# Pool mixer rework: token-major window sums with integer bands, a 32×32 vector turn into channel layout, the last group mix moved inside the first output product, and the PSUM banks re-divided

A Trainium2 kernel in Tile, reviewed for correctness before it was run.

## The reference

~~~python
import math
import jax, jax.numpy as jnp
from jax import lax
import numpy as np
D_MODEL = 2048
BATCH = 1
SEQ = 256
DEPTH = 2
N_HEADS = 32
N_KV_GROUPS = 4
HEADS_PER_GROUP = N_HEADS // N_KV_GROUPS
D_K = 96
D_V = 64
CMP_BLOCK = 32
CMP_STRIDE = 16
CMP_HIDDEN = 256
SLC_BLOCK = 64
N_SLC = 16
WINDOW = 512
Q_BLOCK = 128
N_BUCKETS = 32
MAX_DISTANCE = 128
POOL_WINDOWS = (2, 4, 8, 16)
N_POOL_GROUPS = len(POOL_WINDOWS)
POOL_GROUP = D_MODEL // N_POOL_GROUPS
D_FF = -(-8 * D_MODEL // (3 * 256)) * 256
EPS = 1e-6
NEG_INF = -1e30
FORCE_SCORE = 1e9
N_NSA_LAYERS = (DEPTH + 1) // 2
N_POOL_LAYERS = DEPTH // 2
Q_WIDTH = N_HEADS * D_K
K_WIDTH = N_KV_GROUPS * D_K
V_WIDTH = N_KV_GROUPS * D_V
GATE_WIDTH = 3 * N_HEADS
NSA_SPLITS = (Q_WIDTH, K_WIDTH, V_WIDTH, K_WIDTH, V_WIDTH, K_WIDTH, V_WIDTH, GATE_WIDTH)
NSA_PROJ = sum(NSA_SPLITS)
kernel_name = 'nsa_pool_interleaved_hybrid'
def rms_norm(x, g):
    x32 = x.astype(jnp.float32)
    y = x32 * lax.rsqrt(jnp.mean(x32 * x32, axis=-1, keepdims=True) + EPS)
    return (y * g.astype(jnp.float32)).astype(x.dtype)
def rel_bucket(dist):
    n = jnp.maximum(dist, 0)
    max_exact = N_BUCKETS // 2
    nf = jnp.maximum(n, 1).astype(jnp.float32)
    large = max_exact + (jnp.log(nf / max_exact) / math.log(MAX_DISTANCE / max_exact)
                         * (N_BUCKETS - max_exact)).astype(jnp.int32)
    large = jnp.minimum(large, N_BUCKETS - 1)
    return jnp.where(n < max_exact, n, large)
def masked_softmax(logits, valid):
    p = jax.nn.softmax(jnp.where(valid, logits, NEG_INF), axis=-1)
    return p * valid
def compress(kv, pos, w1, b1, w2):
    B, S, G, dh = kv.shape
    chunks = kv.reshape(B, S // CMP_STRIDE, CMP_STRIDE, G, dh)
    blocks = jnp.concatenate([chunks[:, :-1], chunks[:, 1:]], axis=2)
    blocks = blocks + pos[None, None, :, None, :]
    nc = blocks.shape[1]
    flat = blocks.transpose(0, 1, 3, 2, 4).reshape(B, nc, G, CMP_BLOCK * dh)
    hid = jax.nn.gelu(flat @ w1 + b1)
    return hid @ w2
def selection_overlap(n_cmp, n_slc):
    i = jnp.arange(n_cmp)[:, None]
    j = jnp.arange(n_slc)[None, :]
    ratio = SLC_BLOCK // CMP_STRIDE
    diff = i - ratio * j
    w = jnp.zeros((n_cmp, n_slc), jnp.float32)
    for n in range(CMP_BLOCK // CMP_STRIDE):
        w = w + ((diff + n >= 0) & (diff + n < ratio)).astype(jnp.float32)
    return w
def nsa_mixer(h, w_in, pos_k, pos_v, ck_w1, ck_b1, ck_w2, cv_w1, cv_b1, cv_w2, w_out, rel_bias):
    B, S, _ = h.shape
    G, HG = N_KV_GROUPS, HEADS_PER_GROUP
    proj = h @ w_in
    offs = []
    acc = 0
    for wdt in NSA_SPLITS[:-1]:
        acc += wdt
        offs.append(acc)
    q, k_c, v_c, k_s, v_s, k_w, v_w, g = jnp.split(proj, offs, axis=-1)
    q = q.reshape(B, S, G, HG, D_K) * (D_K ** -0.5)
    gates = jax.nn.sigmoid(g).reshape(B, S, 3, G, HG)
    k_cmp = compress(k_c.reshape(B, S, G, D_K), pos_k, ck_w1, ck_b1, ck_w2)
    v_cmp = compress(v_c.reshape(B, S, G, D_V), pos_v, cv_w1, cv_b1, cv_w2)
    n_cmp = k_cmp.shape[1]
    n_slc = S // SLC_BLOCK
    n_sel = min(N_SLC, n_slc)
    cmp_end = jnp.arange(n_cmp) * CMP_STRIDE + CMP_BLOCK - 1
    overlap = selection_overlap(n_cmp, n_slc)
    k_sb = k_s.reshape(B, n_slc, SLC_BLOCK, G, D_K).transpose(0, 3, 1, 2, 4)
    v_sb = v_s.reshape(B, n_slc, SLC_BLOCK, G, D_V).transpose(0, 3, 1, 2, 4)
    k_wp = jnp.pad(k_w.reshape(B, S, G, D_K), ((0, 0), (WINDOW, 0), (0, 0), (0, 0)))
    v_wp = jnp.pad(v_w.reshape(B, S, G, D_V), ((0, 0), (WINDOW, 0), (0, 0), (0, 0)))
    tbl = rel_bias.astype(jnp.float32).reshape(N_BUCKETS, G, HG)
    tbl_g = tbl.transpose(1, 0, 2)
    b_ix = jnp.arange(B)[:, None, None, None]
    g_ix = jnp.arange(G)[None, :, None, None]
    j_ix = jnp.arange(n_slc)
    def block(qb):
        q0 = qb * Q_BLOCK
        t = q0 + jnp.arange(Q_BLOCK)
        qblk = lax.dynamic_slice_in_dim(q, q0, Q_BLOCK, axis=1)
        gblk = lax.dynamic_slice_in_dim(gates, q0, Q_BLOCK, axis=1)
        dist_c = t[:, None] - cmp_end[None, :]
        valid_c = dist_c >= 0
        logit_c = (jnp.einsum('bqghd,bngd->bghqn', qblk, k_cmp).astype(jnp.float32)
                   + tbl[rel_bucket(dist_c)].transpose(2, 3, 0, 1))
        p_c = masked_softmax(logit_c, valid_c)
        o_c = jnp.einsum('bghqn,bngd->bqghd', p_c.astype(v_cmp.dtype), v_cmp)
        imp = jnp.einsum('bghqn,nj->bgqj', p_c, overlap)
        cur = (t // SLC_BLOCK)[:, None]
        forced = (j_ix[None, :] == 0) | (j_ix[None, :] == cur) | (j_ix[None, :] == cur - 1)
        imp = jnp.where(forced, FORCE_SCORE, imp)
        imp = jnp.where(j_ix[None, :] > cur, -1.0, imp)
        _, idx = lax.top_k(imp, n_sel)
        k_sel = k_sb[b_ix, g_ix, idx]
        v_sel = v_sb[b_ix, g_ix, idx]
        pos_s = idx[..., None] * SLC_BLOCK + jnp.arange(SLC_BLOCK)
        dist_s = t[None, None, :, None, None] - pos_s
        valid_s = (dist_s >= 0).reshape(B, G, 1, Q_BLOCK, n_sel * SLC_BLOCK)
        bias_s = tbl_g[g_ix[..., None], rel_bucket(dist_s)].transpose(0, 1, 5, 2, 3, 4)
        logit_s = (jnp.einsum('bqghd,bgqktd->bghqkt', qblk, k_sel).astype(jnp.float32) + bias_s)
        logit_s = logit_s.reshape(B, G, HG, Q_BLOCK, n_sel * SLC_BLOCK)
        p_s = masked_softmax(logit_s, valid_s)
        o_s = jnp.einsum('bghqn,bgqnd->bqghd', p_s.astype(v_sel.dtype),
                         v_sel.reshape(B, G, Q_BLOCK, n_sel * SLC_BLOCK, D_V))
        k_blk = lax.dynamic_slice_in_dim(k_wp, q0, Q_BLOCK + WINDOW, axis=1)
        v_blk = lax.dynamic_slice_in_dim(v_wp, q0, Q_BLOCK + WINDOW, axis=1)
        s = q0 - WINDOW + jnp.arange(Q_BLOCK + WINDOW)
        dist_w = t[:, None] - s[None, :]
        valid_w = (s[None, :] >= 0) & (dist_w >= 0) & (dist_w < WINDOW)
        logit_w = (jnp.einsum('bqghd,bkgd->bghqk', qblk, k_blk).astype(jnp.float32)
                   + tbl[rel_bucket(dist_w)].transpose(2, 3, 0, 1))
        p_w = masked_softmax(logit_w, valid_w)
        o_w = jnp.einsum('bghqk,bkgd->bqghd', p_w.astype(v_blk.dtype), v_blk)
        return (gblk[:, :, 0, :, :, None] * o_c + gblk[:, :, 1, :, :, None] * o_s
                + gblk[:, :, 2, :, :, None] * o_w)
    outs = lax.map(block, jnp.arange(S // Q_BLOCK))
    o = outs.transpose(1, 0, 2, 3, 4, 5).reshape(B, S, N_HEADS * D_V)
    return o @ w_out
def pool_mixer(h, w_in, w_grp, scale, w_out):
    B, S, D = h.shape
    u = (h @ w_in).astype(jnp.float32)
    cs = jnp.pad(jnp.cumsum(u, axis=1), ((0, 0), (1, 0), (0, 0)))
    t = jnp.arange(S)
    groups = []
    for gi, w in enumerate(POOL_WINDOWS):
        lo, hi = gi * POOL_GROUP, (gi + 1) * POOL_GROUP
        start = jnp.maximum(t + 1 - w, 0)
        total = cs[:, 1:, lo:hi] - cs[:, start, lo:hi]
        cnt = (t + 1 - start).astype(jnp.float32)
        groups.append(total / cnt[None, :, None] - u[:, :, lo:hi])
    pooled = jnp.stack(groups, axis=2)
    mixed = jnp.einsum('bsgc,gcd->bsgd', pooled, w_grp.astype(jnp.float32)).reshape(B, S, D)
    mixed = (mixed * scale.astype(jnp.float32)).astype(h.dtype)
    return mixed @ w_out
def swiglu(h, w_gu, w_down):
    gu = h @ w_gu
    gate, up = gu[..., :D_FF], gu[..., D_FF:]
    return (jax.nn.silu(gate) * up) @ w_down
def _normal(key, shape, scale):
    return jax.random.normal(key, shape, jnp.float32) * scale
def setup_inputs(seed: int = 0) -> dict:
    key = jax.random.key(seed)
    ks = jax.random.split(key, 24)
    A, P = N_NSA_LAYERS, N_POOL_LAYERS
    return {
        'x': _normal(ks[0], (BATCH, SEQ, D_MODEL), 1.0),
        'norm_mix': 1.0 + _normal(ks[1], (DEPTH, D_MODEL), 0.02),
        'norm_ffn': 1.0 + _normal(ks[2], (DEPTH, D_MODEL), 0.02),
        'norm_final': 1.0 + _normal(ks[3], (D_MODEL,), 0.02),
        'rel_bias': _normal(ks[4], (N_BUCKETS, N_HEADS), 0.2),
        'nsa_w_in': _normal(ks[5], (A, D_MODEL, NSA_PROJ), D_MODEL ** -0.5),
        'nsa_pos_k': _normal(ks[6], (A, CMP_BLOCK, D_K), 0.1),
        'nsa_pos_v': _normal(ks[7], (A, CMP_BLOCK, D_V), 0.1),
        'nsa_ck_w1': _normal(ks[8], (A, CMP_BLOCK * D_K, CMP_HIDDEN), (CMP_BLOCK * D_K) ** -0.5),
        'nsa_ck_b1': _normal(ks[9], (A, CMP_HIDDEN), 0.01),
        'nsa_ck_w2': _normal(ks[10], (A, CMP_HIDDEN, D_K), CMP_HIDDEN ** -0.5),
        'nsa_cv_w1': _normal(ks[11], (A, CMP_BLOCK * D_V, CMP_HIDDEN), (CMP_BLOCK * D_V) ** -0.5),
        'nsa_cv_b1': _normal(ks[12], (A, CMP_HIDDEN), 0.01),
        'nsa_cv_w2': _normal(ks[13], (A, CMP_HIDDEN, D_V), CMP_HIDDEN ** -0.5),
        'nsa_w_out': _normal(ks[14], (A, N_HEADS * D_V, D_MODEL), (N_HEADS * D_V) ** -0.5),
        'pool_w_in': _normal(ks[15], (P, D_MODEL, D_MODEL), D_MODEL ** -0.5),
        'pool_w_grp': _normal(ks[16], (P, N_POOL_GROUPS, POOL_GROUP, POOL_GROUP), POOL_GROUP ** -0.5),
        'pool_scale': 1.0 + _normal(ks[17], (P, D_MODEL), 0.1),
        'pool_w_out': _normal(ks[18], (P, D_MODEL, D_MODEL), D_MODEL ** -0.5),
        'ffn_w_gu': _normal(ks[19], (DEPTH, D_MODEL, 2 * D_FF), D_MODEL ** -0.5),
        'ffn_w_down': _normal(ks[20], (DEPTH, D_FF, D_MODEL), D_FF ** -0.5),
    }
def reference(x, norm_mix, norm_ffn, norm_final, rel_bias, nsa_w_in, nsa_pos_k, nsa_pos_v,
              nsa_ck_w1, nsa_ck_b1, nsa_ck_w2, nsa_cv_w1, nsa_cv_b1, nsa_cv_w2, nsa_w_out,
              pool_w_in, pool_w_grp, pool_scale, pool_w_out, ffn_w_gu, ffn_w_down):
    for i in range(DEPTH):
        h = rms_norm(x, norm_mix[i])
        li = i // 2
        if i % 2 == 0:
            x = x + nsa_mixer(h, nsa_w_in[li], nsa_pos_k[li], nsa_pos_v[li],
                              nsa_ck_w1[li], nsa_ck_b1[li], nsa_ck_w2[li],
                              nsa_cv_w1[li], nsa_cv_b1[li], nsa_cv_w2[li],
                              nsa_w_out[li], rel_bias)
        else:
            x = x + pool_mixer(h, pool_w_in[li], pool_w_grp[li], pool_scale[li], pool_w_out[li])
        h = rms_norm(x, norm_ffn[i])
        x = x + swiglu(h, ffn_w_gu[i], ffn_w_down[i])
    return rms_norm(x, norm_final)
_drawn_inputs = setup_inputs
def setup_inputs(seed=0):
    import zlib
    import numpy as np
    out = dict(_drawn_inputs(seed))
    spreads = {}
    factors = {'norm_mix': 3.778,
     'norm_ffn': 2.997,
     'norm_final': 8.66,
     'nsa_pos_k': 8.0,
     'nsa_ck_b1': 25.108,
     'nsa_cv_b1': 32.206,
     'nsa_pos_v': 3.08}
    for name, (base, spread) in spreads.items():
        noise = np.random.default_rng([zlib.crc32(name.encode()), seed]).standard_normal(out[name].shape)
        drawn = base * np.exp(spread * noise) if base else spread * noise
        out[name] = __import__('jax').numpy.asarray(drawn.astype(out[name].dtype))
    for name, factor in factors.items():
        out[name] = (out[name] * factor).astype(out[name].dtype)
    return out
~~~

## The kernel before

This version passed the check below.

Parts that the change does not touch are left out, as marked.

~~~python
import math
from contextlib import ExitStack
from itertools import chain
import numpy as np
import concourse.bass as bass
import concourse.tile as tile
from concourse import mybir
from concourse.masks import make_identity
F32 = mybir.dt.float32
F32R = mybir.dt.float32r
AF = mybir.ActivationFunctionType
OP = mybir.AluOpType
AX = mybir.AxisListType
P = 128
D = 2048
S = 256
KC = D // P
NH = 32
G = 4
HG = NH // G
DK = 96
DV = 64
CB = 32
CS = 16
CH = 256
NC = S // CS - 1
DFF = 5632
FT = DFF // P
EPS = 1e-6
NEG = -1e30
WINDOWS = (2, 4, 8, 16)
GROUPS = (3, 2, 1, 0)
BEHIND = 2
BLK = 1024
VG = 304
QT = NH // 4 * 3
VPAD = (2 * G + 1) * DV
KQ = CS // 4
N5 = 512
NJ = D // N5
FJ = DFF // N5
F1 = 3 * P
XW = S + F1
GC = G * CS
_c = 0
COLS = {}
for _n, _w in (
    ("g_mix1", KC), ("g_ffn0", KC), ("g_ffn1", KC), ("scale", KC), ("b1k", 2),
    ("b1v", 2), ("posk", 6 * KQ), ("posv", CS), ("w2k", 2 * DK), ("w2v", 2 * DV),
    ("valid", 2 * CS), ("tbl", NH), ("onehot", S),
# ... lines 51 to 53 left out
NSMALL = _c
def nsa_pool_trunk(ctx, tc, first, xn, small, band, gfin, w_qk, w_vg, w1k, w1v, w_o,
                   p_in, p_grp, p_out, gu, down, out):
    nc = tc.nc
    ctx.enter_context(nc.allow_non_contiguous_dma(reason="overlapping rows of the bias"))
    cst = ctx.enter_context(tc.tile_pool(name="cst", bufs=1))
    wp = ctx.enter_context(tc.tile_pool(name="wp", bufs=3))
    xgp = ctx.enter_context(tc.tile_pool(name="xgp", bufs=1))
    tmp = ctx.enter_context(tc.tile_pool(name="tmp", bufs=2))
    mm = ctx.enter_context(tc.tile_pool(name="mm", bufs=2, space=bass.MemoryType.PSUM))
    RAW, SPL = 5, 3
    OFF = 24
    stream = []
    def blocks(w, width, sizes, off=0):
        k0 = 0
        for n in sizes:
            stream.append((w[:, k0 * width:(k0 + n) * width], n * width, off))
            k0 += n
    def tiles(w, n, sizes):
# ... lines 73 to 75 left out
    VB = (3, 3, 3, 3, 2, 2)
    mark = len(stream)
    blocks(w_vg[0], VG, VB)
    blocks(w_vg[1], VG, VB)
    large = stream[mark:]
    del stream[mark:]
    blocks(w1k, CH, (4,) * 6)
    blocks(w1v, CH, (4,) * 4)
    for i, b in enumerate(large):
        stream.insert(mark + 2 * i + 1, b)
    tiles(w_qk[8:], QT, (8, 8))
    def wide(w, n, kc):
        for j in range(n):
            blocks(w[j], N5, (2,) * (kc // 2))
    wide(w_o, NJ, KC)
    wide(gu[0], 2 * FJ, KC)
    wide(down[0], NJ, FT)
    for i, g in enumerate(GROUPS):
        wide(p_in[g:g + 1], 1, KC)
        if i:
            blocks(p_grp[GROUPS[i - 1]], BLK, (1, 1), OFF)
    blocks(p_grp[GROUPS[-1]], BLK, (1, 1), OFF)
    wide(p_out, NJ, KC)
    wide(gu[1], 2 * FJ, KC)
    wide(down[1], NJ, FT)
    PARK = KC // 4
    parked = {}
    tail = stream[-PARK:]
    del stream[-PARK:]
    last = len(stream) - (NJ * FT // 2 - PARK)
    for i, b in enumerate(tail):
        parked[last + 8 + 9 * i] = i
        stream.insert(last + 8 + 9 * i, b)
    raws, parts = {}, {}
    state = {"dma": 0, "split": 0, "used": 0, "acc": 0, "more": None, "turn": 4}
    def emit_dma(b):
        src, n, _ = stream[b]
        t = wp.tile([P, BLK], F32, name="wraw", bufs=RAW)
        nc.sync.dma_start(t[:, :n], src)
        raws[b] = t
    def split_tiles(off):
        return [wp.tile([P, BLK + 64], F32R, name=n, bufs=SPL)[:, off:off + BLK]
                for n in ("whi", "wlo")]
    def emit_split(b):
        _, n, off = stream[b]
        t = raws.pop(b)
        if b in parked:
            for c in range(2):
                hi, lo = xg[4 * parked[b] + 2 * c:4 * parked[b] + 2 * c + 2]
                w = t[:, c * N5:(c + 1) * N5]
                nc.scalar.activation(hi, w, AF.Copy)
                nc.vector.tensor_tensor(lo, w, hi.bitcast(F32), op=OP.subtract)
            return
        hi, lo = split_tiles(off)
        nc.scalar.activation(hi[:, :n], t[:, :n], AF.Copy)
        state["lo"] = nc.vector.tensor_tensor(lo[:, :n], t[:, :n], hi[:, :n].bitcast(F32),
                                              op=OP.subtract).ins
        parts[b] = (hi, lo)
    def ahead(b):
        while state["split"] < min(len(stream), b + SPL):
            while state["dma"] <= state["split"]:
                emit_dma(state["dma"])
                state["dma"] += 1
            emit_split(state["split"])
            state["split"] += 1
        while state["dma"] < min(len(stream), b + RAW):
            emit_dma(state["dma"])
            state["dma"] += 1
    later = []
    def some(n=None):
        with tc.issue_after(state["lo"]):
            for f in later[:n]:
                f()
        del later[:n]
    def next_block(beside=0):
        while True:
            b = state["used"]
            ahead(b)
            state["used"] += 1
            if b not in parked:
                some(beside)
                return parts.pop(b)
    def bank(own=False):
        i = state["acc"]
        state["acc"] += 1
        if state["more"] is None or own or i % state["turn"] == 0:
            return mm.tile([P, 512], F32, name="acc")
        return state["more"].tile([P, 512], F32, name="acc")
    def product(ps, hi, lo, x, first, last):
        nc.tensor.matmul(ps, hi, x[:, :S], start=first, stop=False)
        nc.tensor.matmul(ps, hi, x[:, S:], start=False, stop=False)
        nc.tensor.matmul(ps, lo, x[:, :S], start=False, stop=last)
    def gemm(rhs, sizes=(8, 8)):
        ps = bank()[:, :S]
        k, n = 0, sum(sizes)
        for s in sizes:
            hi, lo = next_block()
            for i in range(s):
                product(ps, hi[:, i * P:(i + 1) * P], lo[:, i * P:(i + 1) * P], rhs[k],
                        k == 0, k == n - 1)
                k += 1
        return ps
    def wide_gemm(rhs, own=False, apart=0, beside=0):
        ps = [bank(own) for _ in range(2)]
        n = len(rhs)
        def step(k, hi, lo, t):
            xa, xb = (rhs[k][:, a * S + t * P:a * S + (t + 1) * P] for a in range(2))
            nc.tensor.matmul(ps[t], xa, hi, start=k == 0, stop=False)
            nc.tensor.matmul(ps[t], xa, lo, start=False, stop=False)
            nc.tensor.matmul(ps[t], xb, hi, start=False, stop=k == n - 1)
        for k in range(n - apart):
            if k % 2 == 0:
                w = next_block(beside)
            for t in range(2):
                step(k, *(a[:, k % 2 * N5:(k % 2 + 1) * N5] for a in w), t)
        some()
        for t in range(2):
            for i in range(apart):
                step(n - apart + i, *xg[2 * i:2 * i + 2], t)
        return ps
    sm = cst.tile([P, NSMALL], F32, name="sm")
    eps = cst.tile([P, 1], F32, name="eps")
    def col(name, i=None, p=P):
        a, b = COLS[name]
        return sm[:p, a:b] if i is None else sm[:p, a + i:a + i + 1]
    ident = cst.tile([P, P], F32, name="ident")
    make_identity(nc, ident)
    ones = cst.tile([P, P + P // 4], F32, name="ones")[:, :P]
    nc.vector.memset(ones, 1.0)
    nc.scalar.activation(eps, ones[:, 0:1], AF.Copy, scale=EPS)
    xg = [xgp.tile([P, 2 * S], F32R, name=f"xg{c}") for c in range(KC)]
    rst = xgp.tile([P, S], F32, name="rst")
    rcol = xgp.tile([P, 2], F32, name="rcol")
    def spread(c, x, gain):
        f = col(gain, c) if isinstance(gain, str) else gain
        nc.scalar.activation(xg[c][:, :S], x, AF.Copy, scale=f)
        nc.vector.scalar_tensor_tensor(xg[c][:, S:], x, f, xg[c][:, :S].bitcast(F32),
                                       op0=OP.mult, op1=OP.subtract)
    def row_factors(*accs):
        ps = bank()[:, :2]
        for t in range(2):
            for i, a in enumerate(accs):
                nc.tensor.matmul(ps[:, t:t + 1], a[:, t * P:(t + 1) * P], ones[:, 0:1],
                                 start=i == 0, stop=i == len(accs) - 1)
        a = tmp.tile([P, 2], F32, name="na")
        t = tmp.tile([P, 2], F32, name="nt")
        nc.scalar.activation(t, ps, AF.Sqrt, scale=1.0 / D, bias=eps)
        nc.vector.tensor_scalar(a, ps, 1.0 / D, EPS, op0=OP.mult, op1=OP.add)
        nc.vector.reciprocal(rcol, t)
        nc.vector.scalar_tensor_tensor(t, rcol, -0.5, rcol, op0=OP.mult, op1=OP.mult)
        nc.vector.tensor_tensor(t, t, a, op=OP.mult)
        nc.vector.scalar_tensor_tensor(rcol, t, 1.5, rcol, op0=OP.add, op1=OP.mult)
        ps = bank()[:, :S]
        for t in range(2):
            nc.tensor.transpose(ps[:, t * P:(t + 1) * P], rcol[:, t:t + 1].to_broadcast([P, P]),
                                ident)
        return ps
    def norm(*accs):
        nc.scalar.activation(rst, row_factors(*accs), AF.Copy)
    at = ctx.enter_context(ExitStack())
    ap = at.enter_context(tc.tile_pool(name="ap", bufs=1, reuse_waits="tile"))
    kt = {a: ap.tile([DK, G, 528], F32R, name=f"kt{a}") for a in "hl"}
    v0 = {a: ap.tile([P, 2, VPAD], F32R, name=f"v0{a}") for a in "hl"}
    v1 = ap.tile([P, 2, VPAD], F32, name="v1")
    vc = ap.tile([6 * CS, G, P], F32R, name="vc")
    gall = ap.tile([P, 6 * NH], F32, name="gall")
    gates = gall[:, :4 * NH].rearrange("p (h k) -> p h k", k=4)
    gatec = gall[:, 4 * NH:].rearrange("p (t h) -> p t h", t=2)
    rq = ap.tile([P, 2], F32, name="rq")
    def values(t):
        return t[:, DV:].rearrange("p (g z d) -> p g z d", g=G, z=2)[:, :, 0, :]
    skew = tc.dram_tile([NH, 528], F32, name="skew")
    with tc.tile_pool(name="first", bufs=1, reuse_waits="tile") as fp, \
            tc.tile_pool(name="psF", bufs=6, space=bass.MemoryType.PSUM) as psF:
        state["more"] = psF
        warm = fp.tile([P, S], F32R, name="warm")
        nc.vector.memset(warm.bitcast(F32), 0.0)
        ps = psF.tile([P, 512], F32, name="acc")
        for _ in range(14):
            nc.tensor.matmul(ps[:, :S], warm[:, :P], warm, start=True, stop=True)
        wx = [fp.tile([P, (KC if k == 0 else 0) + XW], F32, name=f"wx{k}") for k in range(KC)]
        gain0 = wx[0][:, :KC]
        xs0, w1 = [], []
        for k in range(KC):
# ... lines 260 to 272 left out
        nc.sync.dma_start(sm, small)
        def heads(ps, j, dst):
            nc.vector.tensor_tensor(dst[:, j, :], ps[:DK], rst[:DK], op=OP.mult)
            nc.vector.tensor_tensor(dst[32 * j:32 * j + 32, 3, :], ps[DK:], rst[DK:], op=OP.mult)
# ... lines 277 to 282 left out
        acc = fp.tile([P, 2, S], F32, name="acc0")
        for q in range(KC // 2):
            s2 = fp.tile([P, 2, S], F32, name="s2", bufs=2) if q else acc
# ... lines 286 to 295 left out
        rrow = fp.tile([NH, 528], F32, name="rrow")
# ... lines 297 to 301 left out
        kab = fp.tile([P, 3 * KQ, GC + 2], F32, name="kab")
        vab = fp.tile([P, CS // 2, GC + 2], F32, name="vab")
# ... lines 304 to 328 left out
        def halves(src, shape, tag):
            hi = fp.tile(shape, F32R, name="h" + tag)
            lo = fp.tile(shape, F32R, name="l" + tag)
# ... lines 332 to 334 left out
        for br in range(2):
            kf = fp.tile([DK, G, S], F32, name="kf")
# ... lines 337 to 351 left out
        def hidden(ab, bias, tag):
# ... lines 353 to 366 left out
            pre = fp.tile([GC + 1, CH], F32, name="pre" + tag)
# ... lines 368 to 370 left out
            hid = fp.tile([P, 2, GC], F32, name="hid" + tag)
            b = fp.tile([P, 2], F32, name="b" + tag)
# ... lines 373 to 388 left out
        def block_values():
# ... lines 390 to 397 left out
            part = [fp.tile([NC, G, DV], F32R, name=f"vp{i}") for i in range(2)]
# ... lines 399 to 446 left out
    o_pool = op.enter_context(tc.tile_pool(name="o_pool", bufs=1, side="right", reuse_waits="tile"))
    oT = [o_pool.tile([P, 2 * S], F32R, name=f"oT{c}") for c in range(KC)]
    hp = at.enter_context(tc.tile_pool(name="hp", bufs=2, reuse_waits="tile"))
    psA = at.enter_context(tc.tile_pool(name="psA", bufs=1, space=bass.MemoryType.PSUM))
    bias = {}
    def load_bias(h):
        bias[h] = hp.tile([P, 400], F32, name="bias", bufs=3)
# ... lines 454 to 457 left out
    def scores(h, qs, pc):
        g, e = h // HG, h % 2
        ps = []
        for tok, c0, n in ((P, 0, 272), (P, 272, S), (0, 0, 272)):
            q = [qs[:, i, tok:tok + P] for i in range(2)]
            k = [kt[t][:, g, c0:c0 + n] for t in "hl"]
            o = psA.tile([P, 512], F32, name="ps_s", bufs=3)[:, :n]
# ... lines 465 to 471 left out
        p = hp.tile([P, 768], F32, name="prob", bufs=4)
        def logits(dst, src, t, c, dims):
            nc.vector.scalar_tensor_tensor(dst, src, rq[:, t:t + 1], view(b, 399 - c, dims),
                                           op0=OP.mult, op1=OP.add)
# ... lines 476 to 481 left out
        mx = hp.tile([P, 4], F32, name="mx")
        su = hp.tile([P, 4], F32, name="su")
# ... lines 484 to 500 left out
    def block_scores(h, pc):
        mx = hp.tile([P, 2, 2], F32, name="mxc")
        su = hp.tile([P, 2, 2], F32, name="suc")
        parts = hp.tile([P, 2, 3, 2, CS], F32R, name="pcp")
# ... lines 505 to 511 left out
        nc.gpsimd.tensor_tensor(su, su, gatec[:, :, h:h + 2], op=OP.mult)
        nc.gpsimd.tensor_tensor(pc, pc, spread4(su), op=OP.mult)
        m = col("valid").rearrange("p (t n) -> p t n", t=2)
        nc.gpsimd.tensor_tensor(pc, pc, m[:, :, None, :].to_broadcast([P, 2, 2, CS]), op=OP.mult)
        x = pc.rearrange("p t e n -> p t (e n)")
        y = parts.rearrange("p t i e n -> p t i (e n)")
        nc.scalar.activation(y[:, :, :2], x[:, :, None, :].to_broadcast([P, 2, 2, 2 * CS]), AF.Copy)
        nc.gpsimd.tensor_tensor(y[:, :, 2], x, y[:, :, 0].bitcast(F32), op=OP.subtract)
        return parts
    def turned(p):
        ps = psA.tile([P, 512], F32, name="ps_t", bufs=2)
        for i, o in enumerate((512, 0, 640, S)):
            nc.tensor.transpose(ps[:, i * P:(i + 1) * P], p[:, o:o + P], ident)
        th = hp.tile([P, 512], F32R, name="th", bufs=3)
        tl = hp.tile([P, 512], F32R, name="tl", bufs=3)
        nc.scalar.activation(th, ps, AF.Copy)
        nc.vector.tensor_tensor(tl, ps, th.bitcast(F32), op=OP.subtract)
        return th, tl
    def turned_rest(p2, pc):
        ps = psA.tile([P, 512], F32, name="ps_t", bufs=2)
        for i, (p, o) in enumerate(((p2[0], P), (p2[0], S + P), (p2[1], P), (p2[1], S + P))):
            nc.tensor.transpose(ps[:, i * P:(i + 1) * P], p[:, o:o + P], ident)
        t1 = hp.tile([P, 512], F32, name="t1", bufs=2)
        nc.scalar.activation(t1, ps, AF.Copy)
        ps = psA.tile([P, 512], F32, name="ps_t", bufs=2)
        for t in range(2):
            nc.tensor.transpose(ps[:6 * CS, t * P:(t + 1) * P],
                                pc[:, t].bitcast(F32).rearrange("p i e n -> p (i e n)"), ident)
        tcm = hp.tile([6 * CS, S], F32R, name="tcm", bufs=2)
        nc.vector.tensor_copy(tcm, ps[:6 * CS, :S])
        return t1, tcm
    def outputs(h, po, th, tl):
        g, odd = h // HG, h % 2
        c = DV * (2 * g + 1 - odd)
        for br in range(2):
            va, vb = (v0[a][:, br, c:c + P] for a in "hl")
            xa, xb = th[:, br * S:(br + 1) * S], tl[:, br * S:(br + 1) * S]
            nc.tensor.matmul(po, va, xa, start=not odd and br == 0, stop=False)
            nc.tensor.matmul(po, va, xb, start=False, stop=False)
            nc.tensor.matmul(po, vb, xa, start=False, stop=False)
    def outputs_rest(h, po, t1, tcm):
        g = h // HG
        for e in range(2):
            c = DV * (2 * g + 1 - e)
            for br in range(2):
                i = 2 * e + br
                nc.tensor.matmul(po[:, P:], v1[:, br, c:c + P], t1[:, i * P:(i + 1) * P],
                                 start=False, stop=False)
        nc.tensor.matmul(po, vc[:, g, :], tcm, start=False, stop=True)
    for h in range(3):
        load_bias(h)
    for q in range(NH // 4):
        q3 = hp.tile([P, 3, 2, S], F32R, name="q3")
        q4 = hp.tile([DK, 2, S], F32R, name="q4")
        for j in range(3):
            ps = gemm(xg)
            nc.scalar.activation(q3[:, j, 0], ps, AF.Copy)
            nc.vector.tensor_tensor(q3[:, j, 1], ps, q3[:, j, 0].bitcast(F32), op=OP.subtract)
            nc.sync.dma_start(q4[32 * j:32 * j + 32].bitcast(F32), q3[DK:, j].bitcast(F32))
        for h in range(4 * q, 4 * q + 4, 2):
            pc = hp.tile([P, 2, 2, CS], F32, name="pc", bufs=3)
            p2 = [scores(i, q4 if i % 4 == 3 else q3[:DK, i % 4], pc) for i in (h, h + 1)]
            pc = block_scores(h, pc)
            po = psA.tile([P, 512], F32, name="ps_o")[:, :S]
            for e in range(2):
                outputs(h + e, po, *turned(p2[e]))
            outputs_rest(h, po, *turned_rest(p2, pc))
            o = oT[h // 2]
            nc.scalar.activation(o[:, :S], po, AF.Copy)
            nc.vector.tensor_tensor(o[:, S:], po, o[:, :S].bitcast(F32), op=OP.subtract)
    at.close()
    xp = ctx.enter_context(tc.tile_pool(name="xp", bufs=1, reuse_waits="tile"))
    state["more"] = ctx.enter_context(tc.tile_pool(name="psB", bufs=4, space=bass.MemoryType.PSUM))
    state["turn"] = 3
    psT = ctx.enter_context(tc.tile_pool(name="psT", bufs=2, space=bass.MemoryType.PSUM))
    xs = xp.tile([P, 2, D], F32, name="xs")
    ssq = xp.tile([P, 2, NJ], F32, name="ssq")
    for t in range(2):
        nc.sync.dma_start(xs[:, t], xn[t * P:(t + 1) * P, :])
    def turn():
        return psT.tile([P, 2 * S], F32, name="turn")
    def row_scale():
        tot = tmp.tile([P, 2], F32, name="tot")
        a = tmp.tile([P, 2], F32, name="na")
        t = tmp.tile([P, 2], F32, name="nt")
        nc.vector.tensor_reduce(tot, ssq, axis=AX.X, op=OP.add)
        nc.scalar.activation(t, tot, AF.Sqrt, scale=1.0 / D, bias=eps)
        nc.vector.tensor_scalar(a, tot, 1.0 / D, EPS, op0=OP.mult, op1=OP.add)
        nc.vector.reciprocal(rcol, t)
        nc.vector.scalar_tensor_tensor(t, rcol, -0.5, rcol, op0=OP.mult, op1=OP.mult)
        nc.vector.tensor_tensor(t, t, a, op=OP.mult)
        nc.vector.scalar_tensor_tensor(rcol, t, 1.5, rcol, op0=OP.add, op1=OP.mult)
    flip = xp.tile([P, 4, S], F32, name="flip")
    def turned_squares(src, dst=flip):
        to = dst.rearrange("p c (t i s) -> i p t c s", t=2, i=4)
        of = src.rearrange("p t (c j s) -> j p t c s", c=4, j=4)
        for i in range(4):
            for j in range(4):
                a, b = (slice(32 * q, 32 * q + 32) for q in (i, j))
                later.append(lambda o=to[i][b], x=of[j][a]: nc.vector.transpose(o, x))
    def residual(j, ps, gain, gf=None):
        xc = [xs[:, t, j * N5:(j + 1) * N5] for t in range(2)]
        for t in range(2):
            nc.vector.tensor_tensor(xc[t], ps[t], xc[t], op=OP.add)
        for t in range(2):
            sq = xp.tile([P, N5], F32, name="sq", bufs=2)
            nc.scalar.activation(sq, xc[t], AF.Square, accum_out=ssq[:, t, j:j + 1])
        if gf is not None:
            for t in range(2):
                nc.gpsimd.tensor_tensor(xc[t], xc[t], gf[j], op=OP.mult)
            return
        turned_squares(xs[:, :, j * N5:(j + 1) * N5])
        for c in range(4 * j, 4 * j + 4):
            later.append(lambda c=c: spread(c, flip[:, c % 4], gain))
    def pairs(pool, n, name):
        both = [pool.tile([P, 2, 2 * S], F32R, name=f"{name}{i}") for i in range(n // 2)]
        return both, [both[c // 2][:, c % 2] for c in range(n)]
    def split_pair(dst, tr):
        src = tr.rearrange("p (c t) -> p c t", c=2)
        nc.scalar.activation(dst[:, :, :S], src, AF.Copy)
        nc.vector.tensor_tensor(dst[:, :, S:], src, dst[:, :, :S].bitcast(F32), op=OP.subtract)
    def ffn(gain, fpool):
        hid4 = [fpool.tile([P, 4, 2 * S], F32R, name=f"hid{f}") for f in range(FJ)]
        hid = [hid4[c // 4][:, c % 4] for c in range(FT)]
        def split_four(t):
            nc.scalar.activation(t[:, :, :S], flip, AF.Copy)
            nc.vector.tensor_tensor(t[:, :, S:], flip, t[:, :, :S].bitcast(F32), op=OP.subtract)
        for f in range(FJ):
            pg = wide_gemm(xg, beside=2 if f else 4)
            if f == 0:
                row_scale()
            sg = [fpool.tile([P, N5], F32, name=f"sg{t}", bufs=1) for t in range(2)]
            for t in range(2):
                nc.scalar.activation(sg[t], pg[t], AF.Silu, scale=rcol[:, t:t + 1])
            pu = wide_gemm(xg, beside=2)
            h = fpool.tile([P, 2, N5], F32, name="h", bufs=2)
            for t in range(2):
                nc.vector.scalar_tensor_tensor(h[:, t], pu[t], rcol[:, t:t + 1], sg[t], op0=OP.mult,
                                               op1=OP.mult)
            turned_squares(h)
            later.append(lambda f=f: split_four(hid4[f]))
        gf = None
        if gain is None:
            some()
            gf = []
            for j in range(0, NJ, 2):
                g2 = fpool.tile([P, 2, N5], F32, name="h", bufs=2)
                nc.sync.dma_start(g2, gfin[:, j * N5:(j + 2) * N5])
                gf += [g2[:, 0], g2[:, 1]]
            nc.scalar.activation(fpool.tile([P, 1], F32, name="root"), sg[1][:, 0:1], AF.Sqrt,
                                 scale=0.0, bias=eps)
        for j in range(NJ - (gf is not None)):
            residual(j, wide_gemm(hid, beside=2), gain, gf)
        if gf is not None:
            ps = wide_gemm(hid, apart=2 * PARK)
            for t in range(2):
                finish(t, ps[t], gf[NJ - 1], fpool)
    def finish(t, ps, g, pool):
        o = D - N5
        x = xs[:, t]
        nc.vector.tensor_tensor(x[:, o:], ps, x[:, o:], op=OP.add)
        sq = xp.tile([P, N5], F32, name="sq", bufs=2)
        nc.scalar.activation(sq, x[:, o:], AF.Square, accum_out=ssq[:, t, NJ - 1:])
        part, a, r, u = (pool.tile([P, 1], F32, name=f"{n}{t}") for n in ("part", "mean", "r", "u"))
        nc.vector.tensor_reduce(part, ssq[:, t, :NJ - 1], axis=AX.X, op=OP.add)
        nc.vector.tensor_scalar(part, part, 1.0 / D, EPS, op0=OP.mult, op1=OP.add)
        nc.vector.tensor_scalar(a, ssq[:, t, NJ - 1:], 1.0 / D, part, op0=OP.mult, op1=OP.add)
        nc.scalar.activation(u, ssq[:, t, NJ - 1:], AF.Sqrt, scale=1.0 / D, bias=part)
        nc.vector.reciprocal(r, u)
        nc.vector.scalar_tensor_tensor(u, r, -0.5, r, op0=OP.mult, op1=OP.mult)
        nc.vector.tensor_tensor(u, u, a, op=OP.mult)
        nc.vector.scalar_tensor_tensor(r, u, 1.5, r, op0=OP.add, op1=OP.mult)
        for i in (2, 0, 3, 1):
            y = x[:, i * N5:(i + 1) * N5]
            if i == NJ - 1:
                nc.vector.scalar_tensor_tensor(y, y, r, g, op0=OP.mult, op1=OP.mult)
            elif i == 2:
                nc.vector.tensor_scalar(y, y, r, None, op0=OP.mult)
            else:
                nc.scalar.activation(y, y, AF.Copy, scale=r)
            (nc.scalar if i == 1 else nc.sync).dma_start(
                out[t * P:(t + 1) * P, i * N5:(i + 1) * N5], y)
    for j in range(NJ):
        residual(j, wide_gemm(oT, own=j == 0, beside=4), "g_ffn0")
    op.close()
    with tc.tile_pool(name="f0", bufs=1, reuse_waits="tile") as fpool:
        ffn("g_mix1", fpool)
    with tc.tile_pool(name="pl", bufs=1, reuse_waits="tile") as pl:
        raw = pl.tile([P, 4, 3 * P], F32, name="raw")
        bh = pl.tile([P, 4, 3 * P], F32R, name="bh")
        bl = pl.tile([P, 4, CS], F32R, name="bl")
        nc.sync.dma_start(raw, band)
        nc.gpsimd.tensor_copy(bh, raw)
        nc.gpsimd.tensor_tensor(bl, raw[:, :, :CS], bh[:, :, :CS].bitcast(F32), op=OP.subtract)
        pooled2, pooled = pairs(pl, KC, "pooled")
        mixed = [pl.tile([P, 2 * S], F32R, name=f"mixed{c}") for c in range(KC)]
        def pool_group(g, first):
            ps = wide_gemm(xg, beside=4)
            if first:
                row_scale()
            uh = [pl.tile([P, N5], F32R, name=f"uh{t}", bufs=2) for t in range(2)]
            ul = [pl.tile([P, N5], F32R, name=f"ul{t}", bufs=2) for t in range(2)]
            for t in range(2):
                r = rcol[:, t:t + 1]
                nc.scalar.activation(uh[t], ps[t], AF.Copy, scale=r)
                nc.vector.scalar_tensor_tensor(ul[t], ps[t], r, uh[t].bitcast(F32), op0=OP.mult,
                                               op1=OP.subtract)
            for q in range(2):
                tr = turn()
                for i in range(2):
                    a = slice((2 * q + i) * P, (2 * q + i + 1) * P)
                    d = tr[:, i * S:(i + 1) * S]
                    nc.tensor.matmul(d, uh[0][:, a], bh[:, g, :S], start=True, stop=False)
                    nc.tensor.matmul(d, ul[0][:, a], bh[:, g, :S], start=False, stop=False)
                    nc.tensor.matmul(d[:, :CS], uh[0][:, a], bl[:, g], start=False, stop=False)
                    nc.tensor.matmul(d[:, P:], uh[1][:, a], bh[:, g, S:], start=False, stop=False)
                    nc.tensor.matmul(d[:, P:], ul[1][:, a], bh[:, g, S:], start=False, stop=True)
                split_pair(pooled2[2 * g + q], tr)
        def mix_group(g):
            for b in range(2):
                hi, lo = next_block()
                for j in range(2):
                    c = 4 * g + 2 * b + j
                    ps = bank()[:, :S]
                    for k in range(4):
                        o = (4 * j + k) * P
                        product(ps, hi[:, o:o + P], lo[:, o:o + P], pooled[4 * g + k], k == 0, k == 3)
                    nc.scalar.activation(mixed[c][:, :S], ps, AF.Copy, scale=col("scale", c))
                    nc.vector.scalar_tensor_tensor(mixed[c][:, S:], ps, col("scale", c),
                                                   mixed[c][:, :S].bitcast(F32), op0=OP.mult,
                                                   op1=OP.subtract)
        for i, g in enumerate(GROUPS):
            pool_group(g, i == 0)
            if i:
                mix_group(GROUPS[i - 1])
        mix_group(GROUPS[-1])
        rhs = [mixed[4 * g + c] for g in GROUPS for c in range(4)]
        for j in range(NJ):
            residual(j, wide_gemm(rhs, beside=4), "g_ffn1")
    with tc.tile_pool(name="f1", bufs=1, reuse_waits="tile") as fpool:
        ffn(None, fpool)
def _buckets():
    n = np.arange(S)
    big = 16 + (np.log(np.maximum(n, 1).astype(np.float32) / np.float32(16))
                / np.float32(math.log(8.0)) * np.float32(16)).astype(np.int32)
    return np.where(n < 16, n, np.minimum(big, 31))
def _lay_out(i):
    f = np.float32
    def block(w):
        k, n = w.shape
        return np.ascontiguousarray(
            w.reshape(k // P, P, n // P, P).transpose(2, 1, 0, 3).reshape(n // P, P, -1))
    def wide(w):
        k, n = w.shape
        return np.ascontiguousarray(
            w.reshape(k // P, P, n // N5, N5).transpose(2, 1, 0, 3).reshape(n // N5, P, -1))
    def fours(w, width=DK):
        cols = []
        for q in range(w.shape[1] // (4 * width)):
            for j in range(3):
                cols.append(np.arange((4 * q + j) * width, (4 * q + j + 1) * width))
                cols.append((4 * q + 3) * width + np.arange(32 * j, 32 * j + 32))
        return w[:, np.concatenate(cols)]
    w = np.asarray(i["nsa_w_in"])[0]
    at = np.cumsum([0, NH * DK, G * DK, G * DV, G * DK, G * DV, G * DK, G * DV, 3 * NH])
    q, kc, vc, ks, vs, kw, vw, g = (w[:, a:b] for a, b in zip(at[:-1], at[1:]))
    a = {}
    a["w_qk"] = block(np.concatenate([fours(ks), fours(kw), vc, fours(q)], axis=1))
    xw = np.concatenate([np.asarray(i["x"])[0].T, fours(kc)], axis=1)
    a["first"] = np.ascontiguousarray(np.concatenate(
        [np.asarray(i["norm_mix"][0]).reshape(KC, P).T,
         xw.reshape(KC, P, XW).transpose(1, 0, 2).reshape(P, -1)], axis=1))
    vg = np.stack([np.concatenate([vs, g[:, :48]], 1), np.concatenate([vw, g[:, 48:]], 1)])
    a["w_vg"] = np.ascontiguousarray(
        vg.reshape(2, KC, P, VG).transpose(0, 2, 1, 3).reshape(2, P, KC * VG))
    w1k = np.asarray(i["nsa_ck_w1"])[0].reshape(2 * KQ, 4, DK, CH)
    w1k = np.concatenate([w1k[:, :3], w1k[:, 3].reshape(2 * KQ, 3, 32, CH)], axis=2)
    a["w1k"] = np.ascontiguousarray(w1k.reshape(6 * KQ, P, CH).transpose(1, 0, 2).reshape(P, -1))
    a["w1v"] = np.ascontiguousarray(
        np.asarray(i["nsa_cv_w1"])[0].reshape(CB // 2, P, CH).transpose(1, 0, 2).reshape(P, -1))
    a["w_o"] = wide(np.asarray(i["nsa_w_out"])[0])
    a["p_in"] = wide(np.asarray(i["pool_w_in"])[0])
    a["p_out"] = wide(
        np.asarray(i["pool_w_out"])[0].reshape(4, D // 4, D)[np.array(GROUPS)].reshape(D, D))
    grp = np.asarray(i["pool_w_grp"])[0]
    a["p_grp"] = np.stack([block(x).transpose(1, 0, 2).reshape(P, -1) for x in grp])
    gu = np.asarray(i["ffn_w_gu"])
    a["gu"] = np.stack([
        np.stack([wide(x[:, :DFF]), wide(x[:, DFF:])], 1).reshape(2 * FJ, P, -1) for x in gu])
    a["down"] = np.stack([wide(x) for x in np.asarray(i["ffn_w_down"])])
    a["xn"] = np.ascontiguousarray(np.asarray(i["x"])[0])
    a["gfin"] = np.ascontiguousarray(np.broadcast_to(np.asarray(i["norm_final"])[None], (P, D)))
    sm = np.zeros((P, NSMALL), f)
    def put(name, v):
        lo, hi = COLS[name]
        sm[:v.shape[0], lo:hi] = v
    def cols(v):
        return np.asarray(v).reshape(-1, P).T
    put("g_mix1", cols(i["norm_mix"][1]))
    for k in range(2):
        put(f"g_ffn{k}", cols(i["norm_ffn"][k]))
    put("scale", cols(i["pool_scale"][0]))
    put("b1k", cols(i["nsa_ck_b1"][0]))
    put("b1v", cols(i["nsa_cv_b1"][0]))
    pk = np.asarray(i["nsa_pos_k"])[0].reshape(2, KQ, 4, DK)
    pk = np.concatenate([pk[:, :, :3], pk[:, :, 3].reshape(2, KQ, 3, 32)], axis=3)
    put("posk", pk.transpose(3, 1, 2, 0).reshape(P, -1))
    put("posv", np.asarray(i["nsa_pos_v"])[0].reshape(2, CS // 2, P).transpose(2, 1, 0).reshape(P, -1))
    put("w2k", np.asarray(i["nsa_ck_w2"])[0].reshape(2, P, DK).transpose(1, 0, 2).reshape(P, -1))
    put("w2v", np.asarray(i["nsa_cv_w2"])[0].reshape(2, P, DV).transpose(1, 0, 2).reshape(P, -1))
    put("tbl", np.asarray(i["rel_bias"]))
    ends = np.arange(NC) * CS + CB - 1
    valid = np.zeros((P, 2, CS), f)
    for t in range(2):
        valid[:, t, :NC] = (t * P + np.arange(P))[:, None] >= ends
    put("valid", valid.reshape(P, -1))
    put("onehot", (_buckets()[None, :] == np.arange(NH)[:, None]).astype(f))
    a["small"] = sm
    s, t = np.arange(S)[:, None], np.arange(S)[None]
    band = np.stack([
        ((s <= t) & (s > t - n)) * (f(1) / np.minimum(t + 1, n).astype(f)) - (s == t).astype(f)
        for n in WINDOWS], 1).astype(f)
    a["band"] = np.ascontiguousarray(np.concatenate([band[:P], band[P:, :, P:]], 2))
    return a
_INS = ["first", "xn", "small", "band", "gfin", "w_qk", "w_vg", "w1k", "w1v", "w_o", "p_in", "p_grp",
        "p_out", "gu", "down"]
def kernel(**inputs):
    import concourse.bacc as _bacc
    from concourse.bass_utils import run_bass_kernel_spmd as _run
    laid = _lay_out(inputs)
    nc = _bacc.Bacc("TRN2", target_bir_lowering=False, num_devices=1)
    arrays, args = {}, []
    for name in _INS:
        a = np.ascontiguousarray(laid[name])
        arrays[f"in_{name}"] = a
        args.append(nc.dram_tensor(f"in_{name}", a.shape, mybir.dt.from_np(a.dtype),
                                   kind="ExternalInput").ap())
    out = nc.dram_tensor("out_x", (S, D), F32, kind="ExternalOutput").ap()
    with tile.TileContext(nc, schedule_with_timeline_sim=True) as tc, ExitStack() as ctx:
        nsa_pool_trunk(ctx, tc, *args, out)
    r = _run(nc, [arrays], core_ids=[0])
    return np.asarray(r.results[0]["out_x"]).reshape(1, S, D)
~~~

## The change

The pool layer now computes its window sums with tokens on partitions: integer band matrices, exact in one F32R pass, are stationary and the projected rows stream at full 512-column width. The per-token 1/count is applied when PSUM is evacuated. The result is turned to channel layout by the deferred 32×32 vector transposes the FFN already uses, which frees the two `psT` banks for general accumulation. To hide that turn for the last group, its mix runs after the first `LATE` weight blocks of the output projection, and the weight stream is reordered to match.

~~~diff
--- before.py
+++ after.py
@@ -30,8 +30,9 @@
 NEG = -1e30
 WINDOWS = (2, 4, 8, 16)
 GROUPS = (3, 2, 1, 0)
 BEHIND = 2
+LATE = 4
 BLK = 1024
 VG = 304
 QT = NH // 4 * 3
 VPAD = (2 * G + 1) * DV
@@ -93,10 +94,14 @@
     for i, g in enumerate(GROUPS):
         wide(p_in[g:g + 1], 1, KC)
         if i:
             blocks(p_grp[GROUPS[i - 1]], BLK, (1, 1), OFF)
+    mark = len(stream)
+    wide(p_out, NJ, KC)
+    late = stream[:]
+    del stream[mark + LATE:], late[:mark + LATE]
     blocks(p_grp[GROUPS[-1]], BLK, (1, 1), OFF)
-    wide(p_out, NJ, KC)
+    stream += late
     wide(gu[1], 2 * FJ, KC)
     wide(down[1], NJ, FT)
     PARK = KC // 4
     parked = {}
@@ -174,17 +179,19 @@
                 product(ps, hi[:, i * P:(i + 1) * P], lo[:, i * P:(i + 1) * P], rhs[k],
                         k == 0, k == n - 1)
                 k += 1
         return ps
-    def wide_gemm(rhs, own=False, apart=0, beside=0):
+    def wide_gemm(rhs, own=False, apart=0, beside=0, between=None):
         ps = [bank(own) for _ in range(2)]
         n = len(rhs)
         def step(k, hi, lo, t):
             xa, xb = (rhs[k][:, a * S + t * P:a * S + (t + 1) * P] for a in range(2))
             nc.tensor.matmul(ps[t], xa, hi, start=k == 0, stop=False)
             nc.tensor.matmul(ps[t], xa, lo, start=False, stop=False)
             nc.tensor.matmul(ps[t], xb, hi, start=False, stop=k == n - 1)
         for k in range(n - apart):
+            if between is not None and k == 2 * LATE:
+                between()
             if k % 2 == 0:
                 w = next_block(beside)
             for t in range(2):
                 step(k, *(a[:, k % 2 * N5:(k % 2 + 1) * N5] for a in w), t)
@@ -580,17 +587,13 @@
             nc.scalar.activation(o[:, :S], po, AF.Copy)
             nc.vector.tensor_tensor(o[:, S:], po, o[:, :S].bitcast(F32), op=OP.subtract)
     at.close()
     xp = ctx.enter_context(tc.tile_pool(name="xp", bufs=1, reuse_waits="tile"))
-    state["more"] = ctx.enter_context(tc.tile_pool(name="psB", bufs=4, space=bass.MemoryType.PSUM))
-    state["turn"] = 3
-    psT = ctx.enter_context(tc.tile_pool(name="psT", bufs=2, space=bass.MemoryType.PSUM))
+    state["more"] = ctx.enter_context(tc.tile_pool(name="psB", bufs=6, space=bass.MemoryType.PSUM))
     xs = xp.tile([P, 2, D], F32, name="xs")
     ssq = xp.tile([P, 2, NJ], F32, name="ssq")
     for t in range(2):
         nc.sync.dma_start(xs[:, t], xn[t * P:(t + 1) * P, :])
-    def turn():
-        return psT.tile([P, 2 * S], F32, name="turn")
     def row_scale():
         tot = tmp.tile([P, 2], F32, name="tot")
         a = tmp.tile([P, 2], F32, name="na")
         t = tmp.tile([P, 2], F32, name="nt")
@@ -622,21 +625,14 @@
             return
         turned_squares(xs[:, :, j * N5:(j + 1) * N5])
         for c in range(4 * j, 4 * j + 4):
             later.append(lambda c=c: spread(c, flip[:, c % 4], gain))
-    def pairs(pool, n, name):
-        both = [pool.tile([P, 2, 2 * S], F32R, name=f"{name}{i}") for i in range(n // 2)]
-        return both, [both[c // 2][:, c % 2] for c in range(n)]
-    def split_pair(dst, tr):
-        src = tr.rearrange("p (c t) -> p c t", c=2)
-        nc.scalar.activation(dst[:, :, :S], src, AF.Copy)
-        nc.vector.tensor_tensor(dst[:, :, S:], src, dst[:, :, :S].bitcast(F32), op=OP.subtract)
+    def split_four(t):
+        nc.scalar.activation(t[:, :, :S], flip, AF.Copy)
+        nc.vector.tensor_tensor(t[:, :, S:], flip, t[:, :, :S].bitcast(F32), op=OP.subtract)
     def ffn(gain, fpool):
         hid4 = [fpool.tile([P, 4, 2 * S], F32R, name=f"hid{f}") for f in range(FJ)]
         hid = [hid4[c // 4][:, c % 4] for c in range(FT)]
-        def split_four(t):
-            nc.scalar.activation(t[:, :, :S], flip, AF.Copy)
-            nc.vector.tensor_tensor(t[:, :, S:], flip, t[:, :, :S].bitcast(F32), op=OP.subtract)
         for f in range(FJ):
             pg = wide_gemm(xg, beside=2 if f else 4)
             if f == 0:
                 row_scale()
@@ -696,16 +692,15 @@
     op.close()
     with tc.tile_pool(name="f0", bufs=1, reuse_waits="tile") as fpool:
         ffn("g_mix1", fpool)
     with tc.tile_pool(name="pl", bufs=1, reuse_waits="tile") as pl:
-        raw = pl.tile([P, 4, 3 * P], F32, name="raw")
-        bh = pl.tile([P, 4, 3 * P], F32R, name="bh")
-        bl = pl.tile([P, 4, CS], F32R, name="bl")
+        bands = pl.tile([P, 4, 3 * P], F32R, name="bands")
+        pooled4 = [pl.tile([P, 4, 2 * S], F32R, name=f"pooled{g}") for g in range(4)]
+        mixed = [pl.tile([P, 2 * S], F32R, name=f"mixed{c}") for c in range(KC)]
+        n = 4 * 3 * P
+        raw = pl.tile([P, n + 8], F32, name="raw")
         nc.sync.dma_start(raw, band)
-        nc.gpsimd.tensor_copy(bh, raw)
-        nc.gpsimd.tensor_tensor(bl, raw[:, :, :CS], bh[:, :, :CS].bitcast(F32), op=OP.subtract)
-        pooled2, pooled = pairs(pl, KC, "pooled")
-        mixed = [pl.tile([P, 2 * S], F32R, name=f"mixed{c}") for c in range(KC)]
+        nc.gpsimd.tensor_copy(bands, raw[:, :n].rearrange("p (g t) -> p g t", g=4))
         def pool_group(g, first):
             ps = wide_gemm(xg, beside=4)
             if first:
                 row_scale()
@@ -715,40 +710,40 @@
                 r = rcol[:, t:t + 1]
                 nc.scalar.activation(uh[t], ps[t], AF.Copy, scale=r)
                 nc.vector.scalar_tensor_tensor(ul[t], ps[t], r, uh[t].bitcast(F32), op0=OP.mult,
                                                op1=OP.subtract)
-            for q in range(2):
-                tr = turn()
-                for i in range(2):
-                    a = slice((2 * q + i) * P, (2 * q + i + 1) * P)
-                    d = tr[:, i * S:(i + 1) * S]
-                    nc.tensor.matmul(d, uh[0][:, a], bh[:, g, :S], start=True, stop=False)
-                    nc.tensor.matmul(d, ul[0][:, a], bh[:, g, :S], start=False, stop=False)
-                    nc.tensor.matmul(d[:, :CS], uh[0][:, a], bl[:, g], start=False, stop=False)
-                    nc.tensor.matmul(d[:, P:], uh[1][:, a], bh[:, g, S:], start=False, stop=False)
-                    nc.tensor.matmul(d[:, P:], ul[1][:, a], bh[:, g, S:], start=False, stop=True)
-                split_pair(pooled2[2 * g + q], tr)
+            ps = [bank() for _ in range(2)]
+            sums = ((0, 0, 0), (1, 1, 0), (1, 2, 1))
+            for t, i, s in sums:
+                w = bands[:, g, i * P:(i + 1) * P]
+                nc.tensor.matmul(ps[t], w, uh[s], start=i < 2, stop=False)
+                nc.tensor.matmul(ps[t], w, ul[s], start=False, stop=i != 1)
+            means = pl.tile([P, 2, N5], F32, name="means")
+            for t in range(2):
+                nc.scalar.activation(means[:, t], ps[t], AF.Copy, scale=raw[:, n + 2 * g + t:n + 2 * g + t + 1])
+            turned_squares(means)
+            later.append(lambda: split_four(pooled4[g]))
         def mix_group(g):
             for b in range(2):
                 hi, lo = next_block()
                 for j in range(2):
                     c = 4 * g + 2 * b + j
                     ps = bank()[:, :S]
                     for k in range(4):
                         o = (4 * j + k) * P
-                        product(ps, hi[:, o:o + P], lo[:, o:o + P], pooled[4 * g + k], k == 0, k == 3)
+                        product(ps, hi[:, o:o + P], lo[:, o:o + P], pooled4[g][:, k], k == 0, k == 3)
                     nc.scalar.activation(mixed[c][:, :S], ps, AF.Copy, scale=col("scale", c))
                     nc.vector.scalar_tensor_tensor(mixed[c][:, S:], ps, col("scale", c),
                                                    mixed[c][:, :S].bitcast(F32), op0=OP.mult,
                                                    op1=OP.subtract)
         for i, g in enumerate(GROUPS):
             pool_group(g, i == 0)
             if i:
                 mix_group(GROUPS[i - 1])
-        mix_group(GROUPS[-1])
         rhs = [mixed[4 * g + c] for g in GROUPS for c in range(4)]
         for j in range(NJ):
-            residual(j, wide_gemm(rhs, beside=4), "g_ffn1")
+            last = None if j else lambda: mix_group(GROUPS[-1])
+            residual(j, wide_gemm(rhs, beside=4, between=last), "g_ffn1")
     with tc.tile_pool(name="f1", bufs=1, reuse_waits="tile") as fpool:
         ffn(None, fpool)
 def _buckets():
     n = np.arange(S)
@@ -827,12 +822,14 @@
     put("valid", valid.reshape(P, -1))
     put("onehot", (_buckets()[None, :] == np.arange(NH)[:, None]).astype(f))
     a["small"] = sm
     s, t = np.arange(S)[:, None], np.arange(S)[None]
-    band = np.stack([
-        ((s <= t) & (s > t - n)) * (f(1) / np.minimum(t + 1, n).astype(f)) - (s == t).astype(f)
-        for n in WINDOWS], 1).astype(f)
-    a["band"] = np.ascontiguousarray(np.concatenate([band[:P], band[P:, :, P:]], 2))
+    many = np.stack([np.minimum(t[0] + 1, n) for n in WINDOWS]).astype(f)
+    band = np.stack([((s <= t) & (s > t - n)) - (s == t) * m
+                     for n, m in zip(WINDOWS, many)], 1).astype(f)
+    a["band"] = np.ascontiguousarray(np.concatenate(
+        [np.concatenate([band[:P], band[P:, :, P:]], 2).reshape(P, -1),
+         (f(1) / many).reshape(4, 2, P).transpose(2, 0, 1).reshape(P, -1)], 1))
     return a
 _INS = ["first", "xn", "small", "band", "gfin", "w_qk", "w_vg", "w1k", "w1v", "w_o", "p_in", "p_grp",
         "p_out", "gu", "down"]
 def kernel(**inputs):
~~~

## The check

The check is the build for the chip, then a run in the instruction-level simulator with its race detector on. The run must end, and the outputs must be finite and agree with the reference within bounds. The ways it can end:

A. it passes
B. a data race: two accesses to the same memory (SBUF, PSUM or DRAM) that nothing orders, a PSUM bank conflict among them
C. a semaphore race: a wait that different increments can meet, or an increment or clear that is not ordered with a wait and can change what the wait sees
D. deadlock or hang: instructions wait on each other for ever, whether the build finds the cycle, the simulator stops, or the run times out
E. NaN or inf turns up in an output or on the way
F. wrong values: finite, but they differ from the reference by more than the check allows
G. a read of memory that was never written or still holds another tile's data, or an access out of bounds
H. the build refuses the kernel: no space, an operand or instruction that the hardware rules do not allow, or a check of the builder such as low-precision accumulation
I. the chip stops the program with an error

## The review, before the run

**Weight stream against consumption.** `late = stream[:]` with the paired `del` leaves four `p_out` blocks in place. Two `p_grp[GROUPS[-1]]` blocks follow, then the remaining `p_out` blocks. In `wide_gemm`, `k == 2 * LATE` is k = 8, so exactly four blocks are used before `between()` takes its two. The orders agree. Total length is unchanged, so the parked positions hold. `rhs` for k = 0..7 is groups 3 and 2, and group 0 is first needed at k = 12. Safe.

**PSUM.** `mm` 2 + `psB` 6 = 8 banks, with `turn` staying at 4. While the first output product holds two banks, `mix_group` takes four more. Of six consecutive `bank()` calls, at most two fall in `mm` and at most five in `psB`. No slot cycle. The interleaved groups lie in different banks, so no start clears another group's written-bits (the Trainium skill's "PSUM — Partial Sum Buffer").

**Band sums.** `sums` gives `ps[0]` one group (start at i=0, stop at its `ul`). `ps[1]` starts at i=1 and stops at i=2. Columns 0–127, 128–255 and 256–383 are s0→t0, s0→t1 and s1→t1, matching the host concatenation. Entries are 0, 1 or 1−m with m ≤ 16, which are small integers. Subtracting the float product from the bool mask is legal numpy. Column `n + 2 * g + t` matches `reshape(4, 2, P).transpose(2, 0, 1)`. `(sum − m·u)/m` is the reference formula. Safe.

**Space.** Pool `pl` needs about 98 KB per partition: bands 6, pooled 32, mixed 32, raw 6, uh/ul 16, means 4 KiB. `f0` needs about 100 KiB, so it fits.

**`means`, one buffer.** The next `wide_gemm` issues every transpose before the next `means` is written. Safe. `flip` has tracked reuse in the same order.

**Deferred work against its reader: the place of least trust.** `pooled4[g]` has one writer, `later.append(lambda: split_four(pooled4[g]))`. Its reader is `mix_group(g)`, through `product(..., pooled4[g][:, k], ...)`. The two are ordered only by when the `later` entries are issued.

`turned_squares(means)` appends 4 × 4 = 16 entries and `split_four` is entry 17. The preceding `wide_gemm` ended with `some()`, so the list holds exactly 17.

For groups 3, 2 and 1 the next `pool_group` runs a full eight-block `wide_gemm(xg, beside=4)`. That drains all 17 before `mix_group`.

For group 0 the drain is shorter:
- `mix_group(GROUPS[2])` calls `next_block()` with `beside=0`, so `some(0)` issues nothing.
- `wide_gemm(rhs, beside=4, between=last)` calls `next_block(4)` at k = 0, 2, 4, 6. That issues 4 × 4 = 16 entries, the transposes only.
- At k = 8, `between()` stands before `next_block(beside)`. `split_four(pooled4[0])` is still queued.
- `mix_group(0)` calls `next_block()`, again with `some(0)`, and emits its matmuls on `pooled4[0]`.
- Entry 17 is issued only at the `next_block(4)` after `between()` returns.

All 48 matmuls of `mix_group(0)` (four outputs, four k, three passes) therefore precede, in code order, the only write of their moving operand. Tile derives dependencies from traced order, so it sees a read with no producer and then a write that must follow the read. It cannot supply the missing edge.

`pooled4[0]` has no earlier write. Its bytes were never written or belong to a tile of the closed `f0` pool, since `pl` reuses that space. The simulator refuses a read of bytes that still belong to an earlier tile, and fills never-written ones with NaN. A builder that stops on a tile with no slot at the read would end the kernel earlier, possibly reported as a stall, since the writer must wait for the reader.

Chances: A 0.05, B 0.02, C 0.01, D 0.10, E 0.07, F 0.03, G 0.64, H 0.07, I 0.01.

Forecast: G

## The result

The version read memory that it had not written, or went out of bounds.

~~~text
RuntimeError: Attempt to read data for sbuf tensor pooled0_11172 (id: 1653) accessed memory that's potentially conflicting with
  - hid0_5947 (line 633, 
~~~

## The repair

A later version passed the same check. Against the failing version:

~~~diff
--- before.py
+++ after.py
@@ -184,18 +184,19 @@
         ps = [bank(own) for _ in range(2)]
         n = len(rhs)
         def step(k, hi, lo, t):
             xa, xb = (rhs[k][:, a * S + t * P:a * S + (t + 1) * P] for a in range(2))
             nc.tensor.matmul(ps[t], xa, hi, start=k == 0, stop=False)
             nc.tensor.matmul(ps[t], xa, lo, start=False, stop=False)
             nc.tensor.matmul(ps[t], xb, hi, start=False, stop=k == n - 1)
         for k in range(n - apart):
             if between is not None and k == 2 * LATE:
+                some()
                 between()
             if k % 2 == 0:
                 w = next_block(beside)
             for t in range(2):
                 step(k, *(a[:, k % 2 * N5:(k % 2 + 1) * N5] for a in w), t)
         some()
         for t in range(2):
             for i in range(apart):
                 step(n - apart + i, *xg[2 * i:2 * i + 2], t)
~~~

## Why

The fault is in the order in which the code issues two things: the write of `pooled4[0]` and the matmuls that read it.

The write is deferred. `pool_group` ends with `turned_squares(means)` and `later.append(lambda: split_four(pooled4[g]))`. The first call appends one transpose for each of 4 × 4 blocks, which is 16 entries. The split is entry 17. Before this, the `wide_gemm(xg, beside=4)` in the same `pool_group` ended with `some()`, so the list holds exactly these 17.

For groups 3, 2 and 1 another `pool_group` comes before their mix. Its `wide_gemm` runs eight blocks at four entries each and then a full `some()`, so the split is issued in time.

Group 0 is last and has no such product behind it:

- `mix_group(GROUPS[2])` calls `next_block()` with `beside=0`. That becomes `some(0)`, which issues nothing.
- The first output product calls `next_block(4)` at k = 0, 2, 4 and 6, which issues 16 entries: every transpose and nothing more.
- At k = 8, `if between is not None and k == 2 * LATE:` calls `between()` before that trip's `next_block(beside)`. Entry 17 is still in the list.
- `mix_group(GROUPS[-1])` also calls `next_block()` with zero, so the list is not touched. Its `product(..., pooled4[g][:, k], ...)` lines emit 48 matmuls that read `pooled4[0]`.
- Only the `next_block(4)` after `between()` would issue `split_four(pooled4[0])`.

Tile derives dependencies from the order of the code. It saw reads of `pooled4[0]` with no producer, followed by the only write. It had no edge to add that would put the write first.

The `pl` pool opens after the `f0` pool closes. At least some of the bytes given to `pooled0` had belonged to `hid0`, the tile `ffn` makes by `name=f"hid{f}"`. Nothing had written them as `pooled0`, so the simulator refused the read. That is the message: a read for `pooled0_11172` conflicting with `hid0_5947`. The printed tensor numbers fit the `hid0` of the first `ffn`, since it is the lower of the two.

The repair adds one line, `some()`, before `between()`. With no argument it issues all of `later`, here the one remaining entry. The split now precedes the matmuls in the code, and Tile can order them. This is a cure: the read gains a real producer. The line acts only where `between` is given, so the other products keep their pace. The repaired version passed with the rest of the change unaltered, so the new stream order, the bank split and the band arithmetic needed no repair.

The message is cut off. It does not show which matmul was refused. By code order the first candidate is the first `product` in `mix_group(0)`.

Raising `beside` to 5 in that one product would issue up to 20 entries before k = 8, and would also be enough by count. Not run.

## On a chip

Yes, by the code: the four outputs of `mix_group(0)` would be computed from whatever the bytes of `pooled4[0]` still held, by the tool message at least partly data of `hid0`, and four of the sixteen `mixed` tiles would be wrong. None of the printed code would raise an error there, so it would probably show only as wrong values; no run on a chip is shown.

## The review in hindsight

The review named the cause and the letter. The step that decided it was the count of the deferred list against the calls that drain it: 17 entries appended, "`some(0)` issues nothing" in `mix_group(GROUPS[2])`, 16 issued at k = 0, 2, 4, 6, and `between()` standing before the fifth `next_block(beside)`.

It then asked what the bytes held. It answered that they "were never written or belong to a tile of the closed `f0` pool", and the message confirms the second with `hid0`.

It also separated group 0 from groups 3, 2 and 1, whose next `wide_gemm` drains the list, so the fault was tied to one call.

It left open an earlier stop by the builder and gave that part of the chance to D. The run shows the kernel reached the simulator. The places it called safe, such as the stream order and the eight banks, are in the repaired version unchanged, and that version passed.

## What to carry to other kernels

When writes are queued as closures and issued a few at a time, count the queue at each reader: entries appended, minus entries issued by every call in between, calls with a quota of zero included. Wherever a consumer is moved, its queued writer must be issued before it, because Tile orders by the code's sequence and cannot see a write that is still in a Python list. Check the last trip of a loop separately, since the earlier trips may be served by a drain in the following trip that the last one does not have.
